# A change to a kernel

A Trainium2 kernel in raw Bass. Each change is traced through the code before it is run; then its result is given, and at the end why.

## The inputs

From the reference program:

~~~python
D_MODEL = 1024
BATCH = 1
SEQ = 1024
DEPTH = 2
CHUNK = 64
N_EVEN = (DEPTH + 1) // 2
N_ODD = DEPTH // 2
RMS_EPS = 1e-6
RWKV_WIDTH = D_MODEL // 2
RWKV_HEAD_DIM = 64
RWKV_HEADS = RWKV_WIDTH // RWKV_HEAD_DIM
RWKV_DECAY_RANK = 64
RWKV_A_RANK = 64
RWKV_GATE_RANK = 128
RWKV_COLS = 3 * RWKV_WIDTH + RWKV_DECAY_RANK + RWKV_A_RANK + RWKV_GATE_RANK
RWKV_GN_EPS = 64e-5
LRU_WIDTH = D_MODEL // 2
LRU_BLOCKS = 8
LRU_BLOCK_DIM = LRU_WIDTH // LRU_BLOCKS
CONV_WIDTH = 4
LRU_C = 8.0
LRU_COLS = 2 * LRU_WIDTH
AB_COLS = RWKV_COLS + LRU_COLS
AB_MIX_WIDTH = RWKV_WIDTH + LRU_WIDTH
HGRN_WIDTH = D_MODEL
HGRN_EXPAND = 128
HGRN_HEADS = HGRN_WIDTH // HGRN_EXPAND
HGRN_COLS = 4 * HGRN_WIDTH
N_GROUPS = 4
EXPERTS_PER_GROUP = 8
N_EXPERTS = N_GROUPS * EXPERTS_PER_GROUP
TOP_K = 2
EXPERT_FF = 512
ROUTE_BLOCK = 128
kernel_name = "hybrid_rwkv7_rglru_hgrn2_hmoe"
~~~

The reference program's inputs, by name, type and shape:

~~~text
x: float32 [1, 1024, 1024]
norm_mix: float32 [2, 1024]
norm_ffn: float32 [2, 1024]
norm_final: float32 [1024]
ab_w_in: float32 [1, 1024, 2816]
rw_mu: float32 [1, 1792]
rw_w0: float32 [1, 512]
rw_w2: float32 [1, 64, 512]
rw_a0: float32 [1, 512]
rw_a2: float32 [1, 64, 512]
rw_g2: float32 [1, 128, 512]
rw_k_k: float32 [1, 512]
rw_k_a: float32 [1, 512]
rw_r_k: float32 [1, 8, 64]
rw_ln_w: float32 [1, 512]
rw_ln_b: float32 [1, 512]
lru_conv_w: float32 [1, 4, 512]
lru_conv_b: float32 [1, 512]
lru_w_a: float32 [1, 8, 64, 64]
lru_b_a: float32 [1, 512]
lru_w_x: float32 [1, 8, 64, 64]
lru_b_x: float32 [1, 512]
lru_lambda: float32 [1, 512]
ab_w_out: float32 [1, 1024, 1024]
c_w_in: float32 [1, 1024, 4096]
c_lower_bound: float32 [2, 1024]
c_norm_w: float32 [1, 1024]
c_w_out: float32 [1, 1024, 1024]
moe_w_group: float32 [2, 1024, 4]
moe_b_group: float32 [2, 4]
moe_w_expert: float32 [2, 1024, 32]
moe_b_expert: float32 [2, 32]
moe_w_gate: float32 [2, 32, 1024, 512]
moe_w_up: float32 [2, 32, 1024, 512]
moe_w_down: float32 [2, 32, 512, 1024]
~~~

## The kernel

This version passes the check below. Parts that the changes do not touch are left out, as marked.

~~~python
from contextlib import ExitStack, contextmanager
import concourse.bass as bass
from concourse import mybir
F32 = mybir.dt.float32
F32R = mybir.dt.float32r
I32 = mybir.dt.int32
U32 = mybir.dt.uint32
ALU = mybir.AluOpType
ACT = mybir.ActivationFunctionType
AX = mybir.AxisListType
P = 128
D = 1024
S = 1024
KT = D // P
TT = S // P
HALF = 512
NH = S // HALF
EPS = 1e-6
W_RW = D // 2
NPAIR = W_RW // P
HD = 64
# ... lines 22 to 27 left out
LEVELS = (1, 2, 4, 8, 16, 32)
# ... lines 29 to 34 left out
def take(eng, sem, n=1):
# ... lines 36 to 39 left out
        self.eng, self.sem, self.n = eng, sem, 0
# ... lines 41 to 45 left out
def phase(nc, c):
    with ExitStack() as ctx:
        held, sems, tag = ExitStack(), [], nc.next_id()
        def sem(name, by_pool_dma=False):
            if by_pool_dma:
                return c.ctx.enter_context(nc.semaphore(f"{name}_{tag}"))
            s = held.enter_context(nc.semaphore(f"{name}_{tag}"))
            sems.append(s)
            return s
        def sb(name, shape, dt=F32):
            return ctx.enter_context(nc.sbuf_tensor(f"{name}_{tag}", shape, dt))
# ... lines 57 to 62 left out
def bcast(ap, axis, n):
    ap = ap.unsqueeze(axis)
    shape = list(ap.shape)
    shape[axis] = n
    return ap.to_broadcast(shape)
# ... lines 68 to 70 left out
def mix_in(nc, c, a, proj, h_T, h_low, b):
# ... lines 72 to 74 left out
    ab, bb = b.ab, b.bb
# ... lines 76 to 87 left out
    with phase(nc, c) as (sem, sb):
        x_in = [sem(f"x_in{t}") for t in range(TT)]
        made, gain_in, squared, var_ready, std_ready, hn_ready, turned, h_high_done, h_low_done, order = (
# ... lines 91 to 122 left out
        ps = c.ps
        flat = lambda ap: ap.rearrange("p h n -> p (h n)")
        chunked = lambda ap: ap.rearrange("p (n q) -> p n q", q=HD)
        bank = lambda i: 2 * (i % 2)
        b_za = lambda j: 4
        with nc.Block() as block:
            @block.sync
            def _(sp):
# ... lines 131 to 161 left out
            def _(pool):
                ch = Chain(pool, made)
                ch(pool.memset(c.ident[:], 1.0))
                ch(pool.affine_select(out=c.ident[:], in_=c.ident[:], pattern=[[-1, P]], compare_op=ALU.is_equal,
                                      fill=0.0, base=0, channel_multiplier=1))
# ... lines 167 to 169 left out
                    ch(pool.memset(c.head_ones[p:p + HD, p:p + HD], 1.0))
                ch(pool.memset(reset, 1.0))
# ... lines 172 to 193 stand in the diff
            @block.tensor
            def _(pe):
                def turn(t):
# ... lines 197 to 199 left out
                    for q in range(KT):
                        last = pe.transpose(ps[:, 4 + 2 * (t % 2) + q // 4, (q % 4) * P:(q % 4 + 1) * P], hn[:, t, q * P:(q + 1) * P],
                                            c.ident[:])
# ... lines 203 to 281 left out
            def _(act):
# ... lines 283 to 288 left out
                def high(t):
                    act.wait_ge(turned, t + 1)
                    bk = 4 + 2 * (t % 2)
                    act.copy(h_T[:, :, t * P:(t + 1) * P], ps[:, bk:bk + 2, :].rearrange("p b (k n) -> p (b k) n", k=4)).then_inc(h_high_done, 1)
                def weight_high(i):
# ... lines 294 to 296 left out
                    act.copy(wh[:, i % 2], wt[:]).then_inc(w_high, 1)
                def evac(i):
# ... lines 299 to 311 left out
                    else:
                        act.copy(into, src).then_inc(copied, 1)
# ... lines 314 to 345 left out
                def decay_rate(j):
                    act.wait_ge(za_summed, j + 1)
                    act.activation(ab[:, j, :], flat(ps[:, 4:6, :]), ACT.Sigmoid, bias=w0[:, j:j + 1]).then_inc(z_done, 1)
                    act.activation(bb[:, j, :], flat(ps[:, 6:8, :]), ACT.Sigmoid, bias=a0[:, j:j + 1]).then_inc(a_done, 1)
# ... lines 350 to 355 left out
                def key_factor(j):
                    act.wait_ge(kk_summed, j + 1)
                    act.wait_ge(a_done, j + 1)
                    act.activation(B4[j], bb[:, j, :], ACT.Identity, scale=k_a[:, j:j + 1], bias=k_a1[:, j:j + 1]).then_inc(mod_done, 1)
# ... lines 360 to 367 left out
                def exps(js):
                    for j in js:
                        act.wait_ge(first_ready, j + 1)
                        act.activation(ab[:, j, :], ab[:, j, :], ACT.Exp, scale=-RATE).then_inc(b3_done, 1)
# ... lines 372 to 435 left out
            def _(dve):
                ch = Chain(dve, order)
                def mean_square(t):
                    dve.wait_ge(squared, t + 1)
                    dve.tensor_scalar(var[:, t:t + 1], ss[:, t:t + 1], 1.0 / D, EPS, ALU.mult, ALU.add).then_inc(var_ready, 1)
# ... lines 441 to 445 left out
                def low(t):
# ... lines 447 to 505 left out
                def decay_sums(js):
# ... lines 507 to 512 left out
                    dve.tensor_copy(mid[:, two], pair[:, :, :, HD // 2 - 1]).then_inc(order, 1)
# ... lines 514 to 517 left out
                    for j in js:
                        ch(dve.tensor_tensor(chunked(B2[j]), chunked(B2[j]), bcast(mid[:, j, :], 2, HD), ALU.subtract))
                        dve.tensor_tensor(ab[:, j, :], B2[j], ab[:, j, :], ALU.subtract).then_inc(first_ready, 1)
# ... lines 521 to 588 left out
def rwkv_chunks(nc, c, a, proj, b):
    r, k, v = (proj[:, t:t + 4, :] for t in (T_R, T_K, T_V))
    ab, bb = b.ab, b.bb
# ... lines 592 to 626 stand in the diff
        bonus, gl = proj[:, T_XB:T_XB + 4, :], proj[:, T_G, :]
        sq, rs = (bb[:, q, :].rearrange("p (f n) -> p f n", f=2) for q in range(2))
        units = [(h, j) for h in range(NH) for j in range(NPAIR)]
        half = lambda u: slice(units[u][0] * HALF, (units[u][0] + 1) * HALF)
        B_SUM, B_C, B_V, B_GATE = (0, 1, 2), (0, 1), (2, 3), (4, 5)
        ps = c.ps
        eye = [c.ident[p:p + HD, p:p + HD] for p in (0, HD)]
# ... lines 634 to 649 stand in the diff
                sp.dma_start(g2[:], a["rw_g2"][0]).then_inc(g2_in, 16)
                sp.wait_ge(x_next, 2 * NLV * NTURN)
                sp.wait_ge(mk_done, NTURN)
                for q in range(KT):
                    sp.dma_start(c.w_out_rows[:, q, :], a["ab_w_out"][0][q * P:(q + 1) * P, :]).then_inc(c.w_out_in[q], 16)
            @block.gpsimd
            def _(pool):
                clear_used(pool, c)
            @block.tensor
            def _(pe):
                def head_sum(u):
# ... lines 661 to 667 stand in the diff
                              stop=True).then_inc(bonus_summed, 1)
                def centre(u):
                    h, j = units[u]
                    pe.wait_ge(y_copied, 2 * NTURN // NH * (h + 1))
# ... lines 672 to 677 left out
                def variance(u):
                    pe.wait_ge(squared, u + 1)
                    if u < 2:
                        pe.wait_ge(x_next, 2 * NLV * NTURN)
                    else:
                        pe.wait_ge(log_done, u - 1)
                    pe.matmul(ps[:, B_V[u % 2], :], c.head_ones[:], sq[:, u % 2, :], start=True, stop=True).then_inc(var_summed, 1)
                def gates(u):
# ... lines 686 to 691 stand in the diff
                    pe.matmul(ps[:, B_GATE[u % 2], :], g2[:, j * P:(j + 1) * P], gl[:, half(u)], start=True, stop=True).then_inc(g_summed, 1)
# ... lines 693 to 717 stand in the diff
                        for m, mv in ((0, ab), (1, r)):
                            for h, q in halves:
                                last = pe.matmul(gram[q, n, m, :], k[q, j, tk], mv[q, j, tk], start=True, stop=True)
# ... lines 721 to 746 stand in the diff
                    for j in range(NPAIR):
                        n = ci * NPAIR + j
                        for h, q in halves:
                            pe.matmul(o_u[q, js(j)], MK[q, f % 2, 0, n, :], tok[q, f % 3, 0, n, :], start=True, stop=False)
                            last = pe.matmul(o_u[q, js(j)], ab[q, j, chunk(f, ci)], SS[q, ci, j, :], start=False, stop=True)
# ... lines 752 to 763 stand in the diff
                    for j in range(NPAIR):
                        n = ci * NPAIR + j
                        for h, q in halves:
                            pe.matmul(o_ds[q, js(j)], tok[q, f % 3, 1, n, :], SA[q, ci, j, :], start=True, stop=False)
                            last = pe.matmul(o_ds[q, js(j)], tok[q, f % 3, 2, n, :], tok[q, f % 3, 0, n, :], start=False, stop=True)
                    last.then_inc(ds_done, 1)
                def y_rows(f, ci):
                    pe.wait_ge(sa_copied, 2 * f + ci + 1)
                    for j in range(NPAIR):
# ... lines 773 to 783 left out
                for f in range(NTURN):
                    nxt, seq = f + 1 < NTURN, f > 0
# ... lines 786 to 792 left out
                    dx(f, 0)
                    if nxt:
                        rows(f + 1, 1)
                        rows(f + 1, 2)
                    else:
                        head_sum(1)
                        head_sum(2)
                    t1(f, 1)
# ... lines 801 to 818 stand in the diff
                        u(f - 1, 1)
# ... lines 820 to 826 stand in the diff
                        gram_k(f + 1)
# ... lines 828 to 834 stand in the diff
                f = NTURN - 1
                u(f, 0)
# ... lines 837 to 839 left out
                ds(f, 0)
# ... lines 841 to 866 left out
            @block.scalar
            def _(act):
# ... lines 869 to 892 stand in the diff
                def sa_out(f, ci):
                    act.wait_ge(sa_done, 2 * f + ci + 1)
                    act.copy(SA[:, ci].rearrange("p j n -> p (j n)"), o_sa).then_inc(sa_copied, 1)
                def y_out(f, ci):
                    act.wait_ge(y_done, 2 * f + ci + 1)
                    act.copy(y[:, :, chunk(f, ci)], o_y.rearrange("p (j n) -> p j n", j=NPAIR)).then_inc(y_copied, 1)
# ... lines 899 to 903 left out
                def inverse_root(u):
# ... lines 905 to 907 left out
                    act.activation(rs[:, u % 2, :], ps[:, B_V[u % 2], :], ACT.Ln, bias=eps[:, 0:1], scale=1.0 / HD).then_inc(log_done, 1)
                    act.wait_ge(log_done, u + 1)
# ... lines 910 to 918 stand in the diff
                    t1_out(f, 0)
                    if seq:
                        u_out(f - 1, 0)
                    if nxt:
# ... lines 923 to 925 left out
                    if nxt:
                        tok_out(f + 1, 2)
# ... lines 928 to 947 stand in the diff
                        y_out(f - 1, 1)
                f = NTURN - 1
# ... lines 950 to 966 left out
                        inverse_root(u - 1)
                inverse_root(len(units) - 1)
# ... lines 969 to 988 stand in the diff
                    ins.then_inc(mk_done, 1)
# ... lines 990 to 1000 stand in the diff
                    stepc = b.step[:, :, 2 * f + ci:2 * f + ci + 1].to_broadcast([P, NPAIR, HD])
                    dve.tensor_tensor(SS[:, 1 - ci], sn[:], stepc, ALU.mult).then_inc(s_ready, 1)
# ... lines 1003 to 1005 left out
                def bonus_rows(u):
                    dve.wait_ge(bonus_summed, u + 1)
                    j = units[u][1]
                    dve.tensor_tensor(bonus[:, j, half(u)], ps[:, B_SUM[u % 3], :], v[:, j, half(u)], ALU.mult).then_inc(bonus_done, 1)
                def finish(u):
# ... lines 1011 to 1020 left out
                    dve.wait_ge(g_summed, u + 1)
# ... lines 1022 to 1028 stand in the diff
                    level(f, 1)
                    x_add(f, 0)
# ... lines 1031 to 1037 stand in the diff
                        dve.memset(eps[:], GN_EPS).then_inc(consts, 1)
                    if not nxt:
                        for u in range(3):
                            bonus_rows(u)
                    if seq:
                        state(f - 1, 0)
                    x_add(f, 2)
# ... lines 1045 to 1047 left out
                    if not nxt:
                        bonus_rows(3)
                        bonus_rows(4)
# ... lines 1051 to 1065 stand in the diff
                for u in range(len(units)):
                    finish(u)
def moe(nc, c, a, layer, y, w_out, next_gain, fetch=None, early=False, h_high=None, h_low=None, out=None):
# ... lines 1069 to 1072 left out
    GU, DN = FF * KT // D, FF // P
    NPC = 2 * GU + DN
    KP = KT // GU
    FAR = 8192.0
    with phase(nc, c) as (sem, sb):
# ... lines 1078 to 1088 left out
        order, summed, group_shift, group_exp, pair_shift, pair_exp, picked, ranked, spread, placed, tables = (
            sem(n) for n in ("order", "summed", "group_shift", "group_exp", "pair_shift", "pair_exp", "picked", "ranked",
# ... lines 1091 to 1098 left out
        ps = c.ps
        def lay(first, *rest):
            for tensors in rest:
                with ExitStack() as under:
                    for name, dt, shape in tensors:
                        at[name] = under.enter_context(nc.sbuf_tensor(f"{name}_moe{layer}", shape, dt))[:]
            for name, dt, shape in first:
                at[name] = sb(name, shape, dt)[:]
        at = {}
# ... lines 1108 to 1130 left out
        xg = sb("x_rows", [P, D])[:]
# ... lines 1132 to 1140 left out
        wr, bias, upper, it = (at[n] for n in ("w_router", "b_router", "tokens_before", "iota"))
# ... lines 1142 to 1146 left out
        sel, both, incl, rank, far, rsel = (at[n] for n in ("sel", "sel_both", "counts", "rank", "far", "rank_sel"))
# ... lines 1148 to 1150 left out
        none, dstf, second = (at[n] for n in ("no_row", "place_f", "second"))
# ... lines 1152 to 1159 left out
        with nc.Block() as block:
            @block.sync
            def _(sp):
# ... lines 1163 to 1226 left out
            def _(pool):
# ... lines 1228 to 1234 left out
                ch(pool.affine_select(out=upper, in_=upper, pattern=[[1, P]], compare_op=ALU.is_gt, fill=0.0,
                                      base=0, channel_multiplier=-1))
# ... lines 1237 to 1279 left out
            def _(act):
                def y_part(t):
                    if t >= 2:
                        act.wait_ge(y_used, t - 1)
                    act.copy(xh[:, t % 2], y[:, :, t * P:(t + 1) * P]).then_inc(y_high, 1)
# ... lines 1285 to 1293 left out
                def turned_out(t):
# ... lines 1295 to 1297 left out
                    act.copy(h_T[:, t % 2, 0:4, :], ps[:, B_TR, :].rearrange("p (k n) -> p k n", k=4)).then_inc(copied_a, 1)
                def high(pieces, fresh=False):
                    for p in pieces:
# ... lines 1301 to 1303 left out
                        act.copy(wh[:, p, :], raw[:, p, :]).then_inc(high_made, 1)
                def x_high(q):
                    take(act, x_turned)
                    act.sem_inc(x_free, 1)
                    act.copy(xh[:, q], ps[:, B_X:B_X + 2, :].rearrange("p b (k n) -> p (b k) n", k=4)).then_inc(order_a, 1)
# ... lines 1309 to 1314 left out
                def hidden_high():
                    take(act, hid_turned)
                    act.copy(hh.rearrange("p k n -> p (k n)"), ps[:, B_H, :]).then_inc(order_a, 1)
# ... lines 1318 to 1320 left out
                def y_out():
                    take(act, d_done)
                    take(act, y_free)
                    act.copy(yb.rearrange("p (b n) -> p b n", b=2), ps[:, B_Y:B_Y + 2, :]).then_inc(y_ready, 1)
# ... lines 1325 to 1349 left out
                def next_high(t):
                    act.wait_ge(next_turned, t + 1)
                    b = 2 * (t % 2)
                    act.copy(h_high[:, :, t * P:(t + 1) * P], ps[:, b:b + 2, :].rearrange("p b (k n) -> p (b k) n", k=4)).then_inc(high_done, 1)
                y_part(0)
                for k in range(KT):
# ... lines 1356 to 1359 left out
                    act.copy(wo_h[:, k, :], w_rows[:, k, :]).then_inc(wo_high, 1)
# ... lines 1361 to 1392 left out
            def _(pe):
# ... lines 1394 to 1524 left out
            def _(dve):
                ch = Chain(dve, order)
                def mean_square(t):
                    dve.wait_ge(squared, t + 1)
                    dve.tensor_scalar(var[:, t:t + 1], ss[:, t:t + 1], 1.0 / D, EPS, ALU.mult, ALU.add).then_inc(var_ready, 1)
# ... lines 1530 to 1555 left out
                    ch(dve.tensor_reduce(col["first"], hot, AX.X, ALU.min))
                    ch(dve.tensor_tensor(hot, hot, bcast(col["first"], 2, n), ALU.is_equal))
                def low(pieces):
# ... lines 1559 to 1602 left out
                dve.tensor_tensor(gsh, g, bcast(col["gmax"], 2, NG), ALU.subtract).then_inc(group_shift, 1)
# ... lines 1604 to 1642 left out
                dve.tensor_tensor(at_blk, at_blk, bcast(place.rearrange("p k t -> p (k t)"), 2, NBLK), ALU.mult).then_inc(spread, 1)
# ... lines 1644 to 1662 left out
                dve.tensor_tensor(src_tok[:], dstf, second, ALU.add).then_inc(tables, 1)
# ... lines 1664 to 1683 left out
                def next_mean(t):
                    dve.wait_ge(next_squared, t + 1)
                    dve.tensor_scalar(var2[:, t:t + 1], ss2[:, t:t + 1], 1.0 / D, EPS, ALU.mult, ALU.add).then_inc(next_var, 1)
# ... lines 1687 to 1707 left out
def hgrn(nc, c, w, lower_bound, norm_w, h_T, h_low, y_T):
    w_t = w.rearrange("(k p) m -> p k m", p=P)
    NL = len(HLEVELS)
    with phase(nc, c) as (sem, sb):
# ... lines 1712 to 1734 left out
        ps = c.ps
        pair = lambda ap: ap.rearrange("p b n -> p (b n)")
        col = lambda t, h: t[:, bass.ds(h, 1)]
        def make_masks(pool):
            ch = Chain(pool, s["masks_made"])
            ch(pool.memset(mask[:], 1.0))
            for i, hw in enumerate(HLEVELS):
                up = mask[:, i, :].rearrange("p (n h q) -> p n h q", h=2, q=hw)
                for pat, base, mult in (([[-2 * hw, P // (2 * hw)], [1000, 2], [0, hw]], -1000, 1),
                                        ([[2 * hw, P // (2 * hw)], [0, 2], [0, hw]], hw - 1, -1)):
                    ch(pool.affine_select(out=up, in_=up, pattern=pat, compare_op=ALU.is_ge, fill=0.0, base=base,
                                          channel_multiplier=mult))
# ... lines 1747 to 1755 left out
        with nc.Block() as block:
            @block.gpsimd
            def _(pool):
# ... lines 1759 to 1761 left out
            def _(sp):
                ORDER = (1, 0, 2, 3)
                sp.dma_start(wt[:], w_t[:, :, ORDER[0] * D:ORDER[0] * D + P]).then_inc(w_in, 16)
                for t, v in ((l0, lower_bound[0]), (l1, lower_bound[1]), (nw, norm_w)):
                    sp.dma_start(t[:], column(v)).then_inc(s["par_in"], 16)
                for m in range(1, 4):
                    take(sp, low_made)
                    sp.sem_inc(w_ready, 1)
                    sp.dma_start(wt[:], w_t[:, :, ORDER[m] * D:ORDER[m] * D + P]).then_inc(w_in, 16)
                with sp.Fori(1, HEADS) as h:
                    for m in range(4):
# ... lines 1773 to 1775 left out
                        sp.dma_start(wt[:], w_t[:, :, bass.ds(h * P + c0, P)]).then_inc(w_in, 16)
# ... lines 1777 to 1780 left out
            def _(pe):
# ... lines 1782 to 1794 left out
                def gram(left, right):
# ... lines 1796 to 1801 left out
                def level_gram(lv):
# ... lines 1803 to 1807 left out
                    for n in range(TT):
                        if hw >= 32:
                            for i in range(m):
                                at = n * P + 2 * hw * i
                                last = pe.matmul(ps[2 * hw * i:2 * hw * i + hw, 4 + b, n * HD + hw * i:n * HD + hw * (i + 1)],
                                                 e[:, at:at + hw], e[:, at + hw:at + 2 * hw], start=True, stop=True)
                        else:
                            for i in range(4):
                                at, m4 = n * P + 32 * i, m // 4
# ... lines 1817 to 1874 left out
            def _(act):
# ... lines 1876 to 1880 left out
                def high(m):
                    take(act, w_in, 16)
                    act.copy(wh[:, m % 2], wt[:]).then_inc(high_made, 1)
# ... lines 1884 to 1907 left out
                def v_rows():
                    take(act, s["v_turned"])
                    act.copy(VR[:].rearrange("p t n -> p (t n)"), pair(ps[:, 6:8, :])).then_inc(s["v_rows_ready"], 1)
                def step(par, more, ahead=True):
# ... lines 1912 to 1928 left out
                    act.copy(KR[:].rearrange("p t n -> p (t n)"), pair(ps[:, 6:8, :])).then_inc(s["kd_rows_ready"], 1)
# ... lines 1930 to 1963 left out
            def _(dve):
                def link(ins):
                    ins.then_inc(s["order"], 1)
                    take(dve, s["order"])
                def low(m):
# ... lines 1969 to 1995 left out
                def pick(lv):
                    b, hw = lv % 2, HLEVELS[lv]
                    m = P // (2 * hw)
                    part = lambda t: t.rearrange("p n (m w) -> p n m w", w=2 * hw)[:, :, :, hw:2 * hw]
# ... lines 2000 to 2002 left out
                    dve.copy_predicated(into, bcast(which, 1, TT), ps[:, 4 + b, :].rearrange("p (n m q) -> p n m q", n=TT, m=m)).then_inc(s["order"], 1)
# ... lines 2004 to 2010 left out
                def scale(lv, par, behind=None):
# ... lines 2012 to 2014 left out
                    dve.tensor_tensor(v[:, :, 0:hw], v[:, :, 0:hw], kv[:, :, 0:hw], ALU.mult).then_inc(s["order"], 1)
# ... lines 2016 to 2094 left out
def trunk(nc, a, out):
    c = Chip()
    with ExitStack() as ctx:
        def sb(name, shape, dt=F32):
            return ctx.enter_context(nc.sbuf_tensor(name, shape, dt))
# ... lines 2100 to 2105 left out
        c.ident = sb("ident", [P, P])
        c.ones = sb("ones", [P, P])
        c.ps = ctx.enter_context(nc.psum_tensor("ps", [P, 8, HALF], F32))
        c.rows = nc.dram_tensor("h_rows", [S, D], F32).ap()
        c.ys = nc.dram_tensor("expert_rows", [2 * S, D], F32).ap()
        c.w_out_in = [ctx.enter_context(nc.semaphore(f"w_out_in{k}")) for k in range(KT)]
        with nc.sbuf_tensor("below_w_out", [P, 3 * KT, D], F32), nc.sbuf_tensor("w_out_rows", [P, KT, D], F32) as c.w_out_rows:
            pass
        with nc.sbuf_tensor("proj", [P, AB_TILES, S], F32) as proj, nc.sbuf_tensor("head_ones", [P, P], F32) as c.head_ones, ExitStack() as mix:
            def mb(name, shape):
                return mix.enter_context(nc.sbuf_tensor(name, shape, F32))
            b = Chip()
            b.ab, b.bb = c.res[:, 0:4, :], c.res[:, 4:8, :]
# ... lines 2119 to 2127 stand in the diff
        with ExitStack() as later:
            y_T = later.enter_context(nc.sbuf_tensor("y_T", [P, KT, S], F32))
            h_T, h_low = (later.enter_context(nc.sbuf_tensor(n, [P, KT, S], F32R)) for n in ("h_high_1", "h_low_1"))
        moe(nc, c, a, 0, proj[:, 0:KT, :], a["ab_w_out"][0], a["norm_mix"][1], fetch=a["x"], early=True, h_high=h_T, h_low=h_low)
        with nc.sbuf_tensor("hgrn_y_h", [P, 3 * KT, S], F32):
            hgrn(nc, c, a["c_w_in"][0], a["c_lower_bound"], a["c_norm_w"][0], h_T, h_low, y_T)
        moe(nc, c, a, 1, y_T[:], a["c_w_out"][0], a["norm_final"], fetch=c.res_rows, out=out)
        with nc.Block() as block:
            @block.gpsimd
            def _(pool):
# ... lines 2138 to 2160 left out
~~~

## The check

Each version is built for the chip and then run in the instruction-level simulator with its race detector on. The run must end, and the outputs must be finite and agree with the reference within bounds. A version can fail by a data race, a semaphore race, a deadlock, NaN or inf, wrong values, a read of memory that it has not written, or a refusal by the build. The simulator fills memory that was never written with NaN and refuses most reads of bytes that still belong to an earlier tile.

## Change 1, to the kernel above

~~~diff
--- before.py
+++ after.py
@@ -172,22 +172,24 @@
                 ch(pool.memset(chunked(reset)[:, :, 0:1], 0.0))
                 pool.wait_ge(za_summed, 4)
                 pool.wait_ge(wa_tanh, 1)
-                for p in (0, HD):
-                    ch(pool.tensor_copy(b.ident64[p:p + HD, :], c.ident[p:p + HD, p:p + HD]))
+                BD = HD // 2
+                for p in range(0, P, BD):
+                    ch(pool.tensor_copy(b.ident32[p:p + BD, :], c.ident[p:p + BD, p:p + BD]))
                 ch(pool.memset(c.lower_1, 1.0))
                 ch(pool.memset(c.upper, 1.0))
                 ch(pool.memset(c.strict_incl, 1.0))
+                def keep(view, pattern, base, mult=0):
+                    ch(pool.affine_select(out=view, in_=view, pattern=pattern, compare_op=ALU.is_ge, fill=0.0,
+                                          base=base, channel_multiplier=mult))
+                for p in range(0, P, BD):
+                    low = c.lower_1[p:p + BD, :].rearrange("p (n h) -> p n h", h=2)
+                    keep(low, [[-2, BD // 2], [-1000, 2]], -1, 1)
+                    keep(low, [[2, BD // 2], [0, 2]], 1, -1)
+                    for i, w in enumerate(LEVELS[:-1]):
+                        up = c.upper[p:p + BD, i, :].rearrange("p (n h q) -> p n h q", h=2, q=w)
+                        keep(up, [[-2 * w, BD // (2 * w)], [1000, 2], [0, w]], -1000, 1)
+                        keep(up, [[2 * w, BD // (2 * w)], [0, 2], [0, w]], w - 1, -1)
                 for p in (0, HD):
-                    def keep(view, pattern, base, mult=0):
-                        ch(pool.affine_select(out=view, in_=view, pattern=pattern, compare_op=ALU.is_ge, fill=0.0,
-                                              base=base, channel_multiplier=mult))
-                    low = c.lower_1[p:p + HD, :].rearrange("p (n h) -> p n h", h=2)
-                    keep(low, [[-2, 32], [-1000, 2]], -1, 1)
-                    keep(low, [[2, 32], [0, 2]], 1, -1)
-                    for i, w in enumerate(LEVELS):
-                        up = c.upper[p:p + HD, i, :].rearrange("p (n h q) -> p n h q", h=2, q=w)
-                        keep(up, [[-2 * w, HD // (2 * w)], [1000, 2], [0, w]], -1000, 1)
-                        keep(up, [[2 * w, HD // (2 * w)], [0, 2], [0, w]], w - 1, -1)
                     keep(c.strict_incl[p:p + HD, 0, :], [[1, HD]], -1, -1)
                     keep(c.strict_incl[p:p + HD, 1, :], [[1, HD]], 0, -1)
             MADE = 8
@@ -592,35 +594,38 @@
     y = ab
     NI = 2 * NPAIR
     NTURN = NCH // 2
-    NLV = len(LEVELS) - 1
+    BD = 32
+    NLV = len(LEVELS) - 2
     W = NPAIR * HD
     with phase(nc, c) as (sem, sb):
-        rows_done, tok_ready, lt_done, lt_out, low_out, mt_done, mt_out = (
-            sem(n) for n in ("rows_done", "tok_ready", "lt_done", "lt_out", "low_out", "mt_done", "mt_out"))
-        x_first, lo_done, masks_done, mk_done, order = (sem(n) for n in ("x_first", "lo_done", "masks_done", "mk_done", "order"))
+        rows_done, tok_ready, lt_done, lt_out, rb_out, far_out, mt_done, mt_out = (
+            sem(n) for n in ("rows_done", "tok_ready", "lt_done", "lt_out", "rb_out", "far_out", "mt_done", "mt_out"))
+        lo_done, masks_done, mk_done, order = (sem(n) for n in ("lo_done", "masks_done", "mk_done", "order"))
         t1_done, t1_copied, dx_done, x_next = (sem(n) for n in ("t1_done", "t1_copied", "dx_done", "x_next"))
+        y_far_done, y_far = sem("y_far_done"), sem("y_far")
         s_ready, u_done, u_copied, sa_done, sa_copied, ds_done, y_done, y_copied = (
             sem(n) for n in ("s_ready", "u_done", "u_copied", "sa_done", "sa_copied", "ds_done", "y_done", "y_copied"))
         g2_in, p_done, bonus_summed, bonus_done = (sem(n) for n in ("g2_in", "p_done", "bonus_summed", "bonus_done"))
         consts, centred, squared, var_summed, log_done, rstd_done, scaled, g_summed, gated = (
             sem(n) for n in ("consts", "centred", "squared", "var_summed", "log_done", "rstd_done", "scaled", "g_summed", "gated"))
-        T1 = sb("t1", [P, NI, HD])
+        T1 = sb("t1", [P, NI, BD])
         SS = sb("state", [P, 2, NPAIR, HD])
         sn = sb("state_sum", [P, NPAIR, HD])
         g2 = sb("g2", [P, W_RW])
-        sb("w_out_place", [P, KT * D + P])
+        sb("w_out_place", [P, KT * D + HALF])
         early = c.w_out_rows[:].rearrange("p k n -> p (k n)")
         at = 0
         def part(n):
             nonlocal at
             at += n
             return early[:, at - n:at]
-        LO = part(NLV * NI * HD).rearrange("p (l i n) -> p l i n", l=NLV, i=NI)
-        LT, MT = (part(4 * NI * HD).rearrange("p (f i m n) -> p f i m n", f=2, i=NI, m=2) for _ in range(2))
-        X = part(2 * NI * HD).rearrange("p (f i n) -> p f i n", f=2, i=NI)
-        LW = part(NI * HD).rearrange("p (i n) -> p i n", i=NI)
+        LO = part(NLV * NI * BD).rearrange("p (l i n) -> p l i n", l=NLV, i=NI)
+        LT = part(4 * NI * BD).rearrange("p (f m i n) -> p f m i n", f=2, m=2, i=NI)
+        RW = part(2 * NI * HD).rearrange("p (f i n) -> p f i n", f=2, i=NI)
+        MT = part(4 * NI * HD).rearrange("p (f i m n) -> p f i m n", f=2, i=NI, m=2)
         tok = sb("row_major", [P, 3, 3, NI, HD])
-        XT = sb("x_inv_t", [P, 3, NI, HD])
+        XX, YT = sb("x_inv", [P, 3, 2, NI, BD]), sb("x_inv_far", [P, 3, NI, BD])
+        FAR = sb("low_far", [P, 2, NI, BD])
         MK, RB = sb("masked_k", [P, 2, 2, NI, HD]), sb("masked_rb", [P, 2, NI, HD])
         U, SA = (sb(n, [P, 2, NPAIR, HD]) for n in ("u_rows", "sa_rows"))
         centring, eps = sb("centring", [P, P]), sb("group_eps", [P, 1])
@@ -634,16 +639,22 @@
         halves = ((0, slice(0, HD)), (1, slice(HD, P)))
         rows_of = lambda ap: ap.rearrange("p k (i m n) -> p (k i) m n", m=2, n=HD)
         gram = rows_of(ps[:, 0:2, :])
-        low = ps[:, 2, :].rearrange("p (i n) -> p i n", n=HD)
+        near = ps[:, 2, :].rearrange("p (m i n) -> p m i n", m=2, n=BD)
+        rb = ps[:, 0, :].rearrange("p (i n) -> p i n", n=HD)
+        far = ps[:, 1, 0:NI * BD].rearrange("p (i n) -> p i n", n=BD)
+        t1_ps = ps[:, 3, 0:NI * BD].rearrange("p (i n) -> p i n", n=BD)
+        far_ps = ps[:, 4, 0:NI * BD].rearrange("p (i n) -> p i n", n=BD)
+        dx_ps = lambda g: ps[:, 4 + g, 0:NI * BD].rearrange("p (m i n) -> p m i n", m=2, n=BD)
+        blocks = [(h, q, bl, slice(h * HD + bl * BD, h * HD + (bl + 1) * BD)) for h, q in halves for bl in range(2)]
+        first, second = ([rw for _, _, bl, rw in blocks if bl == i] for i in range(2))
         ROWS = ((k, 2, 2), (v, 0, 0), (bb, 1, 1))
-        t1_at = lambda g: ps[:, 3, g * W:(g + 1) * W]
-        dx_at = lambda g, m: ps[:, 4 + g, m * W:(m + 1) * W]
         o_y, o_sa, o_ds, o_u = ps[:, 6, 0:W], ps[:, 6, W:2 * W], ps[:, 7, 0:W], ps[:, 7, W:2 * W]
-        of_group = lambda t, g: t[:, g * NPAIR:(g + 1) * NPAIR, :].rearrange("p i n -> p (i n)")
         def js(j):
             return slice(j * HD, (j + 1) * HD)
         def chunk(f, ci):
             return slice(f * P + ci * HD, f * P + (ci + 1) * HD)
+        def block_of(f, ci, bl):
+            return slice(f * P + ci * HD + bl * BD, f * P + ci * HD + (bl + 1) * BD)
         with nc.Block() as block:
             @block.sync
             def _(sp):
@@ -661,7 +672,7 @@
                     pe.wait_ge(p_done, units[u][1] + 1)
                     if u == 0:
                         pe.wait_ge(mt_out, NTURN)
-                        pe.wait_ge(low_out, NTURN)
+                        pe.wait_ge(lt_out, NTURN)
                     if u >= 3:
                         pe.wait_ge(bonus_done, u - 2)
                     pe.matmul(ps[:, B_SUM[u % 3], :], c.head_ones[:], bonus[:, units[u][1], half(u)], start=True,
@@ -686,6 +697,7 @@
                     h, j = units[u]
                     pe.wait_ge(g2_in, 16)
                     if u < 2:
+                        pe.wait_ge(y_far, NTURN)
                         pe.wait_ge(x_next, 2 * NLV * NTURN)
                     else:
                         pe.wait_ge(gated, u - 1)
@@ -693,25 +705,28 @@
                 def rows(f, m):
                     src, bk, _ = ROWS[m]
                     if f:
-                        pe.wait_ge(low_out if m == 0 else mt_out, f)
+                        pe.wait_ge(lt_out if m == 0 else mt_out, f)
                     for n in range(NI):
                         ci, j = divmod(n, NPAIR)
                         for h, q in halves:
                             last = pe.matmul(ps[q, bk, js(n)], src[q, j, chunk(f, ci)], eye[h], start=True, stop=True)
                     last.then_inc(rows_done, 1)
                 def gram_b(f, ci):
-                    pe.wait_ge(tok_ready, 3 * f + 2 + ci)
-                    tk = chunk(f, ci)
+                    pe.wait_ge(tok_ready, 3 * f + 3)
                     for j in range(NPAIR):
                         n = ci * NPAIR + j
-                        for mv, to in ((ab, gram[:, n, 0, :]), (r, gram[:, n, 1, :])):
-                            for h, q in halves:
-                                pe.matmul(to[q], bb[q, j, tk], mv[q, j, tk], start=True, stop=True)
+                        for m, (left, right) in enumerate(((bb, ab), (ab, bb))):
+                            for h, q, bl, rw in blocks:
+                                at = block_of(f, ci, bl)
+                                pe.matmul(near[rw, m, n, :], left[q, j, at], right[q, j, at], start=True, stop=True)
+                        for (h, q), rw in zip(halves, first):
+                            pe.matmul(far[rw, n, :], bb[q, j, block_of(f, ci, 0)], ab[q, j, block_of(f, ci, 1)], start=True, stop=True)
                         for h, q in halves:
-                            last = pe.matmul(low[q, n], ab[q, j, tk], bb[q, j, tk], start=True, stop=True)
+                            last = pe.matmul(rb[q, n, :], bb[q, j, chunk(f, ci)], r[q, j, chunk(f, ci)], start=True, stop=True)
                     last.then_inc(lt_done, 1)
                 def gram_k(f):
-                    pe.wait_ge(lt_out, 2 * f + 2)
+                    pe.wait_ge(rb_out, f + 1)
+                    pe.wait_ge(far_out, f + 1)
                     for n in range(NI):
                         ci, j = divmod(n, NPAIR)
                         tk = chunk(f, ci)
@@ -721,26 +736,35 @@
                     last.then_inc(mt_done, 1)
                 def t1(f, lv):
                     pe.wait_ge(lo_done, NLV * f + lv + 1)
-                    if lv == 0:
-                        pe.wait_ge(x_first, f + 1)
-                    for g in range(2):
-                        if lv:
-                            pe.wait_ge(x_next, 2 * (NLV * f + lv) - 1 + g)
-                        for j in range(NPAIR):
-                            for h, q in halves:
-                                n = g * NPAIR + j
-                                last = pe.matmul(t1_at(g)[q, js(j)], LO[q, lv, n, :], X[q, f % 2, n, :], start=True, stop=True)
+                    for n in range(NI):
+                        if lv and n % NPAIR == 0:
+                            pe.wait_ge(x_next, 2 * (NLV * f + lv) - 1 + n // NPAIR)
+                        for h, q, bl, rw in blocks:
+                            last = pe.matmul(t1_ps[rw, n, :], LO[rw, lv, n, :], XX[rw, f % 3, 0, n, :], start=True, stop=True)
                     last.then_inc(t1_done, 1)
                 def dx(f, lv):
-                    pe.wait_ge(t1_copied, NLV * f + lv + 1)
+                    pe.wait_ge(t1_copied, (NLV + 1) * f + lv + 1)
                     for g in range(2):
-                        for j in range(NPAIR):
-                            for h, q in halves:
-                                n = g * NPAIR + j
-                                if lv < NLV - 1:
-                                    pe.matmul(dx_at(g, 0)[q, js(j)], XT[q, f % 3, n, :], T1[q, n, :], start=True, stop=True)
-                                last = pe.matmul(dx_at(g, 1)[q, js(j)], T1[q, n, :], XT[q, f % 3, n, :], start=True, stop=True)
+                        for i in range(NPAIR):
+                            n = g * NPAIR + i
+                            for h, q, bl, rw in blocks:
+                                pe.matmul(dx_ps(g)[rw, 0, i, :], XX[rw, f % 3, 1, n, :], T1[rw, n, :], start=True, stop=True)
+                                last = pe.matmul(dx_ps(g)[rw, 1, i, :], T1[rw, n, :], XX[rw, f % 3, 1, n, :], start=True, stop=True)
                         last.then_inc(dx_done, 1)
+                def t1_far(f):
+                    pe.wait_ge(far_out, f + 1)
+                    for n in range(NI):
+                        if n % NPAIR == 0:
+                            pe.wait_ge(x_next, 2 * NLV * (f + 1) - 1 + n // NPAIR)
+                        for r0, r1 in zip(first, second):
+                            last = pe.matmul(t1_ps[r1, n, :], FAR[r0, f % 2, n, :], XX[r0, f % 3, 0, n, :], start=True, stop=True)
+                    last.then_inc(t1_done, 1)
+                def dx_far(f):
+                    pe.wait_ge(t1_copied, (NLV + 1) * (f + 1))
+                    for n in range(NI):
+                        for r0, r1 in zip(first, second):
+                            last = pe.matmul(far_ps[r0, n, :], T1[r1, n, :], XX[r1, f % 3, 1, n, :], start=True, stop=True)
+                    last.then_inc(y_far_done, 1)
                 def u(f, ci):
                     pe.wait_ge(s_ready, 2 * f + ci + 1)
                     pe.wait_ge(mk_done, f + 1)
@@ -752,12 +776,15 @@
                     last.then_inc(u_done, 1)
                 def sa(f, ci):
                     pe.wait_ge(u_copied, 2 * f + ci + 1)
-                    pe.wait_ge(x_next, 2 * NLV * (f + 1) - 1 + ci)
+                    pe.wait_ge(y_far, f + 1)
                     if f or ci:
                         pe.wait_ge(y_copied, 2 * f + ci)
                     for j in range(NPAIR):
-                        for h, q in halves:
-                            last = pe.matmul(o_sa[q, js(j)], XT[q, f % 3, ci * NPAIR + j, :], U[q, ci, j, :], start=True, stop=True)
+                        n = ci * NPAIR + j
+                        for r0, r1 in zip(first, second):
+                            pe.matmul(o_sa[r0, js(j)], XX[r0, f % 3, 1, n, :], U[r0, ci, j, :], start=True, stop=True)
+                            pe.matmul(o_sa[r1, js(j)], XX[r1, f % 3, 1, n, :], U[r1, ci, j, :], start=True, stop=False)
+                            last = pe.matmul(o_sa[r1, js(j)], YT[r0, f % 3, n, :], U[r0, ci, j, :], start=False, stop=True)
                     last.then_inc(sa_done, 1)
                 def ds(f, ci):
                     pe.wait_ge(sa_copied, 2 * f + ci + 1)
@@ -801,18 +828,19 @@
                     if seq:
                         sa(f - 1, 0)
                     dx(f, 1)
+                    if seq:
+                        ds(f - 1, 0)
+                    if not nxt:
+                        head_sum(3)
+                    t1(f, 2)
                     if nxt:
                         gram_b(f + 1, 0)
                     else:
-                        head_sum(3)
-                    t1(f, 2)
-                    if seq:
-                        ds(f - 1, 0)
+                        head_sum(4)
                     dx(f, 2)
                     if nxt:
                         gram_b(f + 1, 1)
                     else:
-                        head_sum(4)
                         head_sum(5)
                     t1(f, 3)
                     if seq:
@@ -820,7 +848,7 @@
                     dx(f, 3)
                     if seq:
                         y_rows(f - 1, 0)
-                    t1(f, 4)
+                    t1_far(f)
                     if seq:
                         sa(f - 1, 1)
                     if nxt:
@@ -828,7 +856,7 @@
                     else:
                         head_sum(6)
                         head_sum(7)
-                    dx(f, 4)
+                    dx_far(f)
                     if seq:
                         ds(f - 1, 1)
                         y_rows(f - 1, 1)
@@ -869,24 +897,30 @@
                 def tok_out(f, m):
                     act.wait_ge(rows_done, 3 * f + m + 1)
                     act.copy(tok[:, f % 3, ROWS[m][2]].rearrange("p i n -> p (i n)"), ps[:, ROWS[m][1], :]).then_inc(tok_ready, 1)
-                def gram_out(f, ci):
-                    act.wait_ge(lt_done, 2 * f + ci + 1)
+                def near_out(f):
+                    act.wait_ge(lt_done, 2 * f + 2)
+                    if f >= 2:
+                        act.wait_ge(lo_done, NLV * (f - 1))
+                    act.copy(LT[:, f % 2].rearrange("p m i n -> p (m i n)"), ps[:, 2, :]).then_inc(lt_out, 1)
+                def far_copy(f):
+                    act.wait_ge(lt_done, 2 * f + 2)
+                    act.copy(FAR[:, f % 2].rearrange("p i n -> p (i n)"), ps[:, 1, 0:NI * BD]).then_inc(far_out, 1)
+                def rb_copy(f):
+                    act.wait_ge(lt_done, 2 * f + 2)
                     if f >= 2:
                         act.wait_ge(masks_done, f - 1)
-                    act.copy(LT[:, f % 2, ci * NPAIR:(ci + 1) * NPAIR].rearrange("p i m n -> p (i m n)"), ps[:, ci, :]).then_inc(lt_out, 1)
-                def low_copy(f):
-                    act.wait_ge(lt_done, 2 * f + 2)
-                    if f:
-                        act.wait_ge(x_first, f)
-                    act.copy(LW[:].rearrange("p i n -> p (i n)"), ps[:, 2, :]).then_inc(low_out, 1)
+                    act.copy(RW[:, f % 2].rearrange("p i n -> p (i n)"), ps[:, 0, :]).then_inc(rb_out, 1)
                 def gram_k_out(f):
                     act.wait_ge(mt_done, f + 1)
                     if f >= 2:
                         act.wait_ge(mk_done, f - 1)
                     act.copy(MT[:, f % 2].rearrange("p i m n -> p (i m n)"), ps[:, 0:2, :].rearrange("p b n -> p (b n)")).then_inc(mt_out, 1)
                 def t1_out(f, lv):
-                    act.wait_ge(t1_done, NLV * f + lv + 1)
-                    act.copy(T1[:].rearrange("p i n -> p (i n)"), ps[:, 3, :]).then_inc(t1_copied, 1)
+                    act.wait_ge(t1_done, (NLV + 1) * f + lv + 1)
+                    act.copy(T1[:].rearrange("p i n -> p (i n)"), ps[:, 3, 0:NI * BD]).then_inc(t1_copied, 1)
+                def y_far_out(f):
+                    act.wait_ge(y_far_done, f + 1)
+                    act.copy(YT[:, f % 3].rearrange("p i n -> p (i n)"), ps[:, 4, 0:NI * BD]).then_inc(y_far, 1)
                 def u_out(f, ci):
                     act.wait_ge(u_done, 2 * f + ci + 1)
                     act.copy(U[:, ci].rearrange("p j n -> p (j n)"), o_u).then_inc(u_copied, 1)
@@ -910,9 +944,9 @@
                     act.activation(rs[:, u % 2, :], rs[:, u % 2, :], ACT.Exp, scale=-0.5).then_inc(rstd_done, 1)
                 for m in range(3):
                     tok_out(0, m)
-                gram_out(0, 0)
-                low_copy(0)
-                gram_out(0, 1)
+                near_out(0)
+                far_copy(0)
+                rb_copy(0)
                 gram_k_out(0)
                 for f in range(NTURN):
                     nxt, seq = f + 1 < NTURN, f > 0
@@ -928,20 +962,20 @@
                     if seq:
                         sa_out(f - 1, 0)
                     t1_out(f, 2)
-                    if nxt:
-                        gram_out(f + 1, 0)
                     t1_out(f, 3)
                     if nxt:
-                        low_copy(f + 1)
+                        near_out(f + 1)
                     if seq:
                         u_out(f - 1, 1)
                     if nxt:
-                        gram_out(f + 1, 1)
+                        far_copy(f + 1)
+                        rb_copy(f + 1)
                     if seq:
                         y_out(f - 1, 0)
                     t1_out(f, 4)
                     if seq:
                         sa_out(f - 1, 1)
+                    y_far_out(f)
                     if nxt:
                         gram_k_out(f + 1)
                     if seq:
@@ -969,20 +1003,20 @@
             @block.vector
             def _(dve):
                 ch = Chain(dve, order)
-                ident64 = b.ident64
                 up = lambda lv: bcast(c.upper[:, lv, :], 1, NI)
+                eye_n = bcast(b.ident32, 1, NI)
                 def x_start(f):
-                    dve.wait_ge(low_out, f + 1)
-                    ch(dve.tensor_tensor(X[:, f % 2], LW[:], bcast(c.lower_1, 1, NI), ALU.mult))
-                    dve.tensor_tensor(X[:, f % 2], X[:, f % 2], bcast(ident64, 1, NI), ALU.add).then_inc(x_first, 1)
-                def xt_start(f):
-                    dve.wait_ge(lt_out, 2 * f + 2)
-                    ch(dve.tensor_tensor(XT[:, f % 3], LT[:, f % 2, :, 0, :], up(0), ALU.mult))
-                    dve.tensor_tensor(XT[:, f % 3], XT[:, f % 3], bcast(ident64, 1, NI), ALU.add)
+                    dve.wait_ge(lt_out, f + 1)
+                    dve.tensor_tensor(XX[:, f % 3, 0], LT[:, f % 2, 1], bcast(c.lower_1, 1, NI), ALU.mult).then_inc(order, 1)
+                    ch.n += 1
+                    ch(dve.tensor_tensor(XX[:, f % 3, 1], LT[:, f % 2, 0], up(0), ALU.mult))
+                    dve.tensor_tensor(XX[:, f % 3, 0], XX[:, f % 3, 0], eye_n, ALU.add)
+                    dve.tensor_tensor(XX[:, f % 3, 1], XX[:, f % 3, 1], eye_n, ALU.add)
                 def level(f, lv):
-                    dve.tensor_tensor(LO[:, lv], LT[:, f % 2, :, 0, :], up(lv + 1), ALU.mult).then_inc(lo_done, 1)
+                    dve.tensor_tensor(LO[:, lv], LT[:, f % 2, 0], up(lv + 1), ALU.mult).then_inc(lo_done, 1)
                 def masks_r(f):
-                    dve.tensor_tensor(RB[:, f % 2], LT[:, f % 2, :, 1, :], bcast(c.strict_incl[:, 1, :], 1, NI), ALU.mult).then_inc(masks_done, 1)
+                    dve.wait_ge(rb_out, f + 1)
+                    dve.tensor_tensor(RB[:, f % 2], RW[:, f % 2], bcast(c.strict_incl[:, 1, :], 1, NI), ALU.mult).then_inc(masks_done, 1)
                     dve.wait_ge(mt_out, f + 1)
                     for m in range(2):
                         ins = dve.tensor_tensor(MK[:, f % 2, m], MT[:, f % 2, :, m, :], bcast(c.strict_incl[:, m, :], 1, NI), ALU.mult)
@@ -990,11 +1024,8 @@
                 def x_add(f, lv):
                     for g in range(2):
                         dve.wait_ge(dx_done, 2 * (NLV * f + lv) + g + 1)
-                        if lv < NLV - 1:
-                            xg = of_group(X[:, f % 2], g)
-                            dve.tensor_tensor(xg, xg, dx_at(g, 0), ALU.add)
-                        xt = of_group(XT[:, f % 3], g)
-                        dve.tensor_tensor(xt, xt, dx_at(g, 1), ALU.add).then_inc(x_next, 1)
+                        x = XX[:, f % 3, :, g * NPAIR:(g + 1) * NPAIR, :]
+                        dve.tensor_tensor(x, x, dx_ps(g), ALU.add).then_inc(x_next, 1)
                 def state(f, ci):
                     dve.wait_ge(ds_done, 2 * f + ci + 1)
                     ch(dve.tensor_tensor(sn[:], SS[:, ci], o_ds.rearrange("p (j n) -> p j n", j=NPAIR), ALU.add))
@@ -1022,7 +1053,6 @@
                     dve.tensor_tensor(o, o, ps[:, B_GATE[u % 2], :], ALU.mult).then_inc(gated, 1)
                 dve.memset(SS[:, 0], 0.0).then_inc(s_ready, 1)
                 x_start(0)
-                xt_start(0)
                 level(0, 0)
                 for f in range(NTURN):
                     nxt, seq = f + 1 < NTURN, f > 0
@@ -1031,7 +1061,6 @@
                     level(f, 2)
                     level(f, 3)
                     x_add(f, 1)
-                    level(f, 4)
                     if f == 0:
                         dve.scalar_tensor_tensor(out=centring[:], in0=c.head_ones[:], scalar=-1.0 / HD, in1=c.ident[:], op0=ALU.mult,
                                                  op1=ALU.add).then_inc(consts, 1)
@@ -1051,15 +1080,10 @@
                     x_add(f, 3)
                     if nxt:
                         x_start(f + 1)
-                    else:
-                        bonus_rows(5)
-                    x_add(f, 4)
-                    if nxt:
-                        xt_start(f + 1)
                         level(f + 1, 0)
                     else:
-                        bonus_rows(6)
-                        bonus_rows(7)
+                        for u in range(5, 8):
+                            bonus_rows(u)
                     if seq:
                         state(f - 1, 1)
                 state(NTURN - 1, 0)
@@ -2119,9 +2143,9 @@
             b.ln_w, b.ln_b, b.r_k = mb("ln_w", [P, NPAIR]), mb("ln_b", [P, NPAIR]), mb("r_k", [P, NPAIR])
             b.step = mb("step", [P, NPAIR, NCH])
             masks = proj[:, T_WA, :]
-            c.lower_1, b.ident64 = masks[:, 0:HD], masks[:, HD:2 * HD]
+            c.lower_1, b.ident32 = masks[:, 0:HD // 2], masks[:, HD:HD + HD // 2]
             c.strict_incl = masks[:, 2 * HD:4 * HD].rearrange("p (m n) -> p m n", m=2)
-            c.upper = masks[:, 4 * HD:(4 + len(LEVELS)) * HD].rearrange("p (m n) -> p m n", n=HD)
+            c.upper = masks[:, 4 * HD:4 * HD + (len(LEVELS) - 1) * HD // 2].rearrange("p (m n) -> p m n", n=HD // 2)
             with nc.sbuf_tensor("h_high", [P, KT, S], F32R) as h_T, nc.sbuf_tensor("h_low", [P, KT, S], F32R) as h_low:
                 mix_in(nc, c, a, proj, h_T, h_low, b)
             rwkv_chunks(nc, c, a, proj, b)
~~~

### Trace

1. The diff, in order.
- Pool masks: `ident64` becomes `ident32`; `lower_1` and `upper` are built in four 32-partition blocks, with `LEVELS[:-1]`.
- Setup: NLV 5 to 4; `x_first` and `low_out` go; `rb_out`, `far_out`, `y_far_done`, `y_far` come. T1 halves, `w_out_place` grows by 384 floats, LO/LT/RW/MT are re-laid, X/XT become XX/YT, FAR is new.
- PSUM views: near in bank 2, rb in 0, far in 1, t1 in 3, dx in 4 and 5, far_ps in 4.
- PE: `head_sum` and `gates` waits, `gram_b`, `gram_k`, `t1`, `dx`, new `t1_far` and `dx_far`, `sa`, turn order.
- ACT: `near_out`, `far_copy`, `rb_copy`, `y_far_out`, new order.
- DVE: `x_start`, `level`, `masks_r`, `x_add`, order.
- trunk: mask slices.

2. Masks. `lower_1` is columns 0:32, `ident32` 64:96, `strict_incl` 128:256, `upper` 256:416, all inside 1024. For `low`, p-2n-1000h-1>=0 and 2n+1-p>=0 leave row 2n+1, column 2n. Every width is memset before its selects, and the four p blocks cover 128 partitions. `up(lv+1)` with lv up to 3 reads index 4 of 5.

3. Is the inverse still right? near m=0 holds bb^T ab (L transposed), m=1 holds L. `x_start` gives I+L and its transpose on pairs. T1 = L X, and the two dx products are XLX and its transpose. Five widths 1..16 finish each 32-block. `t1_far` puts L21·X11 on `second` rows. `dx_far` contracts those rows with X22 transposed, leaving X21 transposed on `first` rows. `sa` gives X11·U1, and X22·U2 + X21·U1. The algebra closes.

4. Are unwritten bytes copied? `far_copy` reads bank 1 columns 0:256 on all partitions; second rows are not written by far, but `rows(f, 2)` filled the bank. `t1_out(f,4)` reads first rows left by `t1(f,3)`. `y_far_out` reads second rows of bank 4 left by `dx`. All finite.

5. Counts. x_next is 8 a turn. `t1(f,1)` waits 8f+1+g, which x_add(f,0) gives; `t1_far` at f=0 waits 7 and 8, given by x_add(0,3), and at f=7 waits 63 and 64. dx_done is 8 a turn, matching `2*(NLV*f+lv)+g+1`. t1_done is 5 a turn, so `(NLV+1)*f+lv+1` fits lv=4. lo_done is 4 a turn; `near_out(f)` waits 4(f-1), the last level of turn f-2, whose LT slot it overwrites. lt_done is 2 a turn and all three ACT readers wait 2f+2.

6. PSUM reuse. Banks 0 and 1: `gram_k` waits rb_out and far_out. Bank 2: `rows(f,0)` waits lt_out f, which near_out(f-1) gives. Bank 3: `t1_far` follows `dx(f,3)`, which waited on the copy. Bank 4 under `dx_far`: `t1_far` waited for both x_next increments of x_add(f,3). Could `dx(f+1,0)` overwrite bank 4 under `y_far_out(f)`? It waits for t1_copied 5(f+1)+1, from an ACT copy issued after `y_far_out`; the Trainium skill's PSUM page calls that queue strict FIFO, and the copy itself needs T1 data produced later. Completion order rests on that. `gates` additionally waits y_far. `variance` uses banks 2 and 3 after the final `dx_far` has waited on T1.

7. SBUF reuse. XX slot f%3: x_start(f+1) overwrites turn f-2, whose last reader sa(f-2,1) ran on PE in turn f-1, before the dx(f,3) awaited by x_add(f,3). FAR's two slots: far_copy(f+1) replaces f-1, read by t1_far(f-1) before lt_done 2f+4. YT has three slots. RW waits masks_done. T1 is overwritten only after the next t1_done, behind `dx_far` in PE order, and matmuls complete in program order.

8. DVE read-after-write. In `x_start` the first product increments order and `ch.n += 1` counts it; the following chained product waits for both, so the two adds see finished data. x_add is separated from them by level, t1 and dx. `lo_done` from the later level covers the adds for PE, through DVE order.

9. Deadlock? PE, middle turn: t1(f,2), gram_b, dx(f,2), gram_b, t1(f,3), u, dx(f,3), y_rows, t1_far, sa, gram_k, dx_far, ds, y_rows. ACT: t1_out 2, 3, near, u_out, far, rb, y_out, t1_out 4, sa_out, y_far_out, gram_k_out. Each ACT wait has its PE producer earlier than anything depending on it. Last turn: head_sum(3), (4), (5) need bonus_done 1, 2, 3, and DVE runs bonus_rows 0..2 before x_add(f,2). head_sum(6), (7) need 4 and 5, run before x_add(f,3). The PE prologue is left out; the new wait `3 * f + 3` needs rows(0,2) before gram_b(0,0), which the printed lines do not contradict.

10. Early area: 1024+1024+1024+2048 = 5120 of 8192 floats. The w_out load waits x_next 64 and mk_done 8, covering the readers of LO, LT, RW and MT. Placement: proj 90112, head_ones 512, small tensors with alignment 352, T1 1024, state 2048, sum 1024, g2 2048 give start 97120, end 131936; w_out_rows spans 98304 to 131072. Covered.

11. Space, bytes: 131936 + tok 18432 + XX 6144 + YT 3072 + FAR 2048 + MK 8192 + RB 4096 + U/SA 4096 + centring and eps 516 = 178532. Residual tensor 32768 (taken from the eight slices of `c.res`) plus ident and ones 1024 give 212324, against about 212,800. The margin is about 500 bytes; lines 2100 to 2105 are left out, so a further persistent tensor is a real but unshown risk.

12. `sa` accumulates into second rows from row tile r1, then from row tile r0, in bank 6. The Trainium skill's PSUM page warns that two row tiles writing one bank × quadrant can collide on silicon. They are two PE instructions in queue order; no start=True touches that quadrant between them, so in-order execution keeps the sum. Operands start at 0/32/64/96 with 32 rows or at 0/64 with 64 rows, which is legal.

13. No certain fault was found. The riskiest new access is the cross-tile accumulation in `sa`, guarded by `pe.wait_ge(y_far, f + 1)` for YT and by PE order for the sum; next come space and bank 4 reuse. The forecast is a pass.

Verdict before the run: it passes the check (chance of passing: 77 in 100).

### Result

The version failed with a data race.

~~~text
PsumBankConflict: PSUM bank conflict (core 0): PE WRITE(ps) and the earlier PE WRITE(ps) both use PSUM bank 6, partitions 32-63, and nothing orders them: the earlier instruction is PE instruction #2138 and engine PE is only synchronized with PE instructions through #2072. PSUM collision: two Tensor Engine matmuls from different row tiles (stationary operands at SBUF partitions 32 and 0, tiling mode 32x32) write the same PSUM bank quadrant (partitions 32-63 and 32-63) without ordering. The PE array runs different row tiles of one tiling mode concurrently; on trn2 this is NRT error 1004 (PSUM_COLLISION) at 4 or more fp32 columns per matmul and silently wrong sums at 1-2 columns.
Prior Instruction I-3346 :  PE Matmult out=[dt.float32@ps_set+134400:[[4096, 32], [1, 64]]] in=[dt.float32@u_rows_2260_set+16384:[[512, 32], [1, 64]], dt.float32@x_inv_2260_set+49408:[[1536, 32], [1, 32]]] start_tensor_calc=True stop_tensor_calc=False tile_size=(32, 32) tile_position=(32, 32) 
Current Instruction I-3347 :  PE Matmult out=[dt.float32@ps_set+134400:[[4096, 32], [1, 64]]] in=[dt.float32@u_rows_2260_set:[[512, 32], [1, 64]], dt.float32@x_inv_far_2260_set:[[768, 32], [1, 32]]] start_tensor_calc=False stop_tensor_calc=True tile_size=(32, 32) tile_position=(0, 32) 
~~~

## Trying a fix

Step 12 met this fault and excused it. I-3346 is the `XX[r1` product and I-3347 the `YT[r0` product, both into bank 6, partitions 32-63. Queue order does not order different row tiles; the repair must form both terms in one 64-row matmul.

~~~diff
--- before.py
+++ after.py
@@ -764,4 +764,5 @@
                     for n in range(NI):
                         for r0, r1 in zip(first, second):
+                            pe.matmul(far_ps[r1, n, :], c.ident[r1, r1], XX[r1, f % 3, 1, n, :], start=True, stop=True)
                             last = pe.matmul(far_ps[r0, n, :], T1[r1, n, :], XX[r1, f % 3, 1, n, :], start=True, stop=True)
                     last.then_inc(y_far_done, 1)
@@ -782,8 +783,7 @@
                     for j in range(NPAIR):
                         n = ci * NPAIR + j
-                        for r0, r1 in zip(first, second):
+                        for (h, q), r0, r1 in zip(halves, first, second):
                             pe.matmul(o_sa[r0, js(j)], XX[r0, f % 3, 1, n, :], U[r0, ci, j, :], start=True, stop=True)
-                            pe.matmul(o_sa[r1, js(j)], XX[r1, f % 3, 1, n, :], U[r1, ci, j, :], start=True, stop=False)
-                            last = pe.matmul(o_sa[r1, js(j)], YT[r0, f % 3, n, :], U[r0, ci, j, :], start=False, stop=True)
+                            last = pe.matmul(o_sa[r1, js(j)], YT[q, f % 3, n, :], U[q, ci, j, :], start=True, stop=True)
                     last.then_inc(sa_done, 1)
                 def ds(f, ci):
~~~

`dx_far` now also passes X22 transposed through the identity onto the second rows of bank 4, and the full-height copy in `y_far_out` stacks it under X21 transposed in `YT`. One 64-row matmul then yields both terms, so each quadrant of `o_sa` has one row tile. No count or space changes. `t1_far` has already waited for the final `XX`. Later ordering on banks 3, 4 and 6, which the stopped run did not reach, is the remaining risk. Chance of passing: 84 in 100.

The patched version passed the check.

The pass confirms that `sa` with one row tile per quadrant has no conflict, and that no later fault was hidden; no run tested the `dx_far` hunk alone, and the patched version was not run on a chip. The patch cures the fault and keeps the 32-row split. It joins the two 32-row products on the second rows of `sa` into one 64-row matmul, which removes 16 matmuls a turn, and adds 16 identity matmuls a turn in `dx_far`. The text before the patch said that the repair must take this form, which is too strong: a wait between the two writes, or separate banks with a later sum, would also meet the rule. The printed lines show no other place to mend.

## Why change 1 failed

The deciding rule is in the message and on the Trainium skill's PSUM page: two TensorE writes from different row tiles of one tiling mode into one bank × quadrant collide unless software orders them. Before the change, `sa` wrote each `o_sa[q, js(j)]` once, from `XT[q, ...]`, which protected these lines. A chip would be harmed: each matmul has 64 fp32 columns, above the 4 at which the skill page measured error 1004.

The trace in hindsight. Step 12 cited the row-tile warning, then dismissed it: "They are two PE instructions in queue order" and "in-order execution keeps the sum". It assumed that program order of matmuls also orders writes from different row tiles, though the cited rule concerns two TensorE writes. No `pe.wait_ge` stands between them, and the fault is met on every `sa` call.

Step 13 repeated the error by calling the sum guarded "by PE order"; its other guard, `y_far`, does cover the bytes of `YT`, but not the two PSUM writes. Step 6 leaned on the order of the ScalarE queue, which the PSUM page calls strict FIFO, but the bank 4 reuse there also has a copy and a wait in between, so it holds. The margin of about 500 bytes in step 11 was no fault: the patched version adds no tensor and passed. The conclusions of steps 10 and 11 hold.

To carry over. When a change splits matmuls into row tiles of 32 or 64 rows, compare the stationary start partitions of all matmuls that write one PSUM bank × quadrant, accumulation groups included. If they differ within one tiling mode, queue order is not enough: put a wait or an explicit drain between the writes, send them to different banks or quadrants, or join them in one matmul.
